# A change to a kernel

A Trainium2 kernel in Tile. Each change is traced through the code before it is run; then its result is given, and at the end why.

## The inputs

From the reference program:

~~~python
D_MODEL = 1024
BATCH = 1
SEQ = 256
DEPTH = 2
HGRN_HEADS = 8
HGRN_EXPAND = 128
HGRN_VDIM = 128
HGRN_KEY_WIDTH = HGRN_HEADS * HGRN_EXPAND
HGRN_VAL_WIDTH = HGRN_HEADS * HGRN_VDIM
HGRN_SCALE = HGRN_EXPAND ** -0.5
CHUNK = 64
F_MIN = 1e-6
CONV_CH = D_MODEL
CONV_K = 3
D_FF = 2816
N_EXPERTS = 8
TOP_K = 2
EPS = 1e-6
N_DENSE = (DEPTH + 1) // 2
N_MOE = DEPTH // 2
IN_SPLITS = (HGRN_KEY_WIDTH, HGRN_KEY_WIDTH, HGRN_VAL_WIDTH, HGRN_VAL_WIDTH,
             CONV_CH, CONV_CH, CONV_CH, D_MODEL, D_MODEL)
IN_WIDTH = sum(IN_SPLITS)
HEAD_DIM = 64
ROT_DIM = HEAD_DIM // 4
ROPE_THETA = 500000.0
Q_BLOCK = 128
NEG = -1e30
PLE_DIM = 256
DA_HEADS = 4
DA_QK = DA_HEADS * 2 * HEAD_DIM
DA_VDIM = 2 * HEAD_DIM
DA_WIDTH = DA_HEADS * DA_VDIM
DSA_HEADS = 8
DSA_WIDTH = DSA_HEADS * HEAD_DIM
IDX_HEADS = 8
IDX_DIM = 64
DSA_TOPK_MAX = 256
NSA_GROUPS = 2
NSA_HPG = 4
NSA_HEADS = NSA_GROUPS * NSA_HPG
NSA_WIDTH = NSA_HEADS * HEAD_DIM
KV_C = NSA_GROUPS * HEAD_DIM
CMP_LEN = 32
def setup_inputs(seed=0):
    out = dict(first_inputs(seed))
    for name, value in second_inputs(seed + 1).items():
        if name != "x":
            out[name + "_2"] = value
    return out
def setup_inputs(seed=0):
    import zlib
    import numpy as np
    out = dict(_drawn_inputs(seed))
    spreads = {}
    factors = {'lower_bounds': 4.711,
     'norm_g_2': 3.622,
     'diff_lambda_2': 3.309,
     'diff_subln_g_2': 8.0,
     'cmp_pe_k_2': 8.0,
     'cmp_pe_v_2': 4.64,
     'ple_norm_g_2': 70.36,
     'final_norm_g_2': 22.705}
    for name, (base, spread) in spreads.items():
        noise = np.random.default_rng([zlib.crc32(name.encode()), seed]).standard_normal(out[name].shape)
        drawn = base * np.exp(spread * noise) if base else spread * noise
        out[name] = __import__('jax').numpy.asarray(drawn.astype(out[name].dtype))
    for name, factor in factors.items():
        out[name] = (out[name] * factor).astype(out[name].dtype)
    return out
~~~

## The kernel

This version passes the check below. Parts that the changes do not touch are left out, as marked.

~~~python
import math
from contextlib import ExitStack
import concourse.bass as bass
import concourse.tile as tile
from concourse import mybir
from concourse._compat import with_exitstack
F32 = mybir.dt.float32
F32R = mybir.dt.float32r
BF16 = mybir.dt.bfloat16
I32 = mybir.dt.int32
U32 = mybir.dt.uint32
AF = mybir.ActivationFunctionType
OP = mybir.AluOpType
AX = mybir.AxisListType
P = 128
T = 256
D = 1024
KB = 8
HEADS = 8
FF = 2816
NE = 8
EPS = 1e-6
F_MIN = 1e-6
HSCALE = 128 ** -0.5
NEG = -1e30
class _Op:
    def __init__(self, hi, lo, per):
        self.hi, self.lo, self.per = hi, lo, per
    def _get(self, ts, kb, n):
        t, r = ts[kb // self.per], kb % self.per
        return t[:, r:r + n, :]
    def h(self, kb):
        return self._get(self.hi, kb, 1)[:, 0, :]
    def l(self, kb):
        return self._get(self.lo, kb, 1)[:, 0, :]
    def pair(self, u):
        return [self._get(t, 2 * u, 2).rearrange("p a t -> p (a t)") for t in (self.hi, self.lo)]
class _Squares:
    def __init__(self, k):
        self.k = k
        self.acc = k.act.tile([P, 2, T], F32, tag=k.sqtag, name="sqa", bufs=2)
    def add(self, u, scale=None):
        k, nc = self.k, self.k.nc
        dst = self.acc if u == 0 else k.t512().rearrange("p (a t) -> p a t", a=2)
        for j in range(1 if scale is None else 2):
            s = slice(None) if scale is None else slice(j, j + 1)
            src = k.xT[:, 2 * u:2 * u + 2, :][:, s, :]
            sc = 1.0 if scale is None else scale[:, 2 * u + j:2 * u + j + 1]
            nc.scalar.activation(dst[:, s, :], src, AF.Square, scale=sc)
        if u:
            nc.gpsimd.tensor_add(self.acc, self.acc, dst)
    def mean(self):
        k, nc = self.k, self.k.nc
        ps = k.psa()
        for i in range(2):
            for j in range(2):
                nc.tensor.matmul(ps[:, i * P:(i + 1) * P], self.acc[:, j, i * P:(i + 1) * P], k.ones,
                                 start=j == 0, stop=j == 1)
        ms = k.sml.tile([P, 2], F32, tag="ms", name="ms")
        nc.vector.tensor_scalar(ms, ps[:, 0:T].rearrange("p (i c) -> p i c", i=2)[:, :, 0], 1.0 / D, None, OP.mult)
        return ms
class _Norm:
    def __init__(self, k, col):
        self.k, self.col = k, col
        self.x = k.kop_pair()
        self.sq = _Squares(k)
    def block(self, u):
        k = self.k
        for m in (2 * u, 2 * u + 1):
            k.split(self.x.h(m), self.x.l(m), k.xT[:, m, :], self.col[:, m:m + 1])
        self.sq.add(u)
    def finish(self):
        k = self.k
        self.rt = k.rsqrt(self.sq.mean(), 2)
        self.rb = k.bcast_rows(self.rt, "rb")
        return self
class _Route:
    def __init__(self, k, col, rw):
        self.k, self.col, nc = k, col, k.nc
        self.xw = k.slot(0, name="xw")
        self.hh = k.act.tile([P, 2, D], F32R, tag="s1", name="hh")
        self.hl = k.act.tile([P, 2, D], F32R, tag="s2", name="hl")
        self.rw = k.sml.tile([P, KB, NE], F32, tag="rw", name="rw", bufs=1)
        nc.scalar.dma_start(self.rw, rw.rearrange("(kb p) e -> p kb e", p=P))
        self.lg = k.psa()
        self.sq = _Squares(k)
    def block(self, u):
        k, nc, PE = self.k, self.k.nc, self.k.nc.tensor
        for m in (2 * u, 2 * u + 1):
            nc.scalar.activation(self.xw[:, m, :], k.xT[:, m, :], AF.Copy, scale=self.col[:, m:m + 1])
            PE.matmul(self.lg[0:NE, 0:T], self.rw[:, m, :], self.xw[:, m, :], start=m == 0, stop=m == KB - 1)
        self.sq.add(u)
        ps = k.psa()
        for i in range(2):
# ... lines 95 to 99 left out
    def finish(self):
        self.rt = self.k.rsqrt(self.sq.mean(), 2)
        return self
class _Norm2:
    def __init__(self, k):
        self.k = k
        self.x = k.kop_pair()
        self.wf = k.vcol("final_norm", 0)
        self.sq = [_Squares(k), _Squares(k)]
        for u in range(4):
            for m in (2 * u, 2 * u + 1):
                k.split(self.x.h(m), self.x.l(m), k.xT[:, m, :], k.wfg[:, m:m + 1])
            self.sq[0].add(u)
            self.sq[1].add(u, self.wf)
        if k.stop == "blk1":
            self.finish()
    def finish(self):
        k, nc = self.k, self.k.nc
        V = nc.vector
        ms1, ms2 = self.sq[0].mean(), self.sq[1].mean()
        r1 = k.rsqrt(ms1, 2)
        t = k.sml.tile([P, 2], F32, tag="n2t", name="n2t")
        V.tensor_mul(t, r1, r1)
        V.tensor_mul(t, t, ms2)
        r2 = k.rsqrt(t, 2)
        self.rt = k.sml.tile([P, 2], F32, tag="n2r", name="n2r")
        V.tensor_mul(self.rt, r1, r2)
        self.rb = k.bcast_rows(self.rt, "rb")
        r1b = k.bcast_rows(r1, "rb")
        for m in range(KB):
            V.scalar_tensor_tensor(k.xT[:, m, :], k.xT[:, m, :], self.wf[:, m:m + 1], r1b, OP.mult, OP.mult)
        return self
class _Final:
    def __init__(self, k):
        self.k = k
        self.sq = _Squares(k)
        self.y = [k.act.tile([P, 4, T], F32, tag="t4", name="yf", bufs=5) for _ in range(2)]
        self.col = k.vcol("final_norm_g_2", 0)
    def block(self, u):
        k, nc = self.k, self.k.nc
        for m in (2 * u, 2 * u + 1):
            nc.vector.tensor_scalar(self.y[m // 4][:, m % 4, :], k.xT[:, m, :], self.col[:, m:m + 1], None, OP.mult)
        self.sq.add(u)
    def finish(self):
        k, nc = self.k, self.k.nc
        rt = k.rsqrt(self.sq.mean(), 2)
        for i in range(2):
            for hf in range(2):
                ps = k.psa()
                for j in range(4):
                    nc.tensor.transpose(ps[:, j * P:(j + 1) * P], self.y[hf][:, j, i * P:(i + 1) * P], k.ident)
                t = k.t512()
                k.scaled(t, ps, rt[:, i:i + 1])
                nc.sync.dma_start(k.out[0, i * P:(i + 1) * P, hf * 512:hf * 512 + 512], t)
class _Kernel:
    def __init__(self, ctx, tc, a, out):
        self.ctx, self.tc, self.nc, self.a, self.out = ctx, tc, tc.nc, a, out
        pool = lambda name, bufs, **kw: ctx.enter_context(tc.tile_pool(name=name, bufs=bufs, **kw))
        self.cst = pool("cst", 1)
        self.tmp = pool("tmp", 4)
    def pools(self, ctx, n, raw, wsp, kop, kper, pg, pa):
        self.sqtag = ("xl", "sqa")[n - 1]
        pool = lambda name, bufs, **kw: ctx.enter_context(self.tc.tile_pool(name=f"{name}{n}", bufs=bufs, **kw))
        self.kper = kper
        self.sml = pool("sml", 3)
        self.rawp = pool("rawp", raw)
        self.wsp = pool("wsp", wsp)
        self.kop = pool("kop", kop)
        self.act = pool("act", 1)
        self.pg = pool("pg", pg, space=bass.MemoryType.PSUM)
        self.pa = pool("pa", pa, space=bass.MemoryType.PSUM)
    def kop_pair(self, nkb=KB):
        per = self.kper
        mk = lambda: [self.kop.tile([P, per, T], F32R, tag="kop", name="kop") for _ in range(0, nkb, per)]
        return _Op(mk(), mk(), per)
    def psg(self):
        return self.pg.tile([P, 512], F32, tag="pg", name="pg")
    def psa(self):
        return self.pa.tile([P, 512], F32, tag="pa", name="pa")
    def t512(self):
        return self.tmp.tile([P, 512], F32, tag="t512", name="t512")
    def split(self, hi, lo, src, scale):
        nc = self.nc
        nc.scalar.activation(hi, src, AF.Copy, scale=scale)
        nc.vector.scalar_tensor_tensor(lo, src, scale, hi.bitcast(F32), OP.mult, OP.subtract)
    def split1(self, hi, lo, src):
        nc = self.nc
        nc.scalar.activation(hi, src, AF.Copy)
        nc.vector.tensor_sub(lo, src, hi.bitcast(F32))
    def load(self, src, shape):
        n = math.prod(shape)
        raw = self.rawp.tile([P, 2048], F32, tag="raw", name="raw")
        v = raw[:, :n]
        if len(shape) == 2:
            v = v.rearrange("p (a b) -> p a b", a=shape[0])
        self.nc.sync.dma_start(v, src)
        return v
    def wsplit(self, raw, shape):
        n = math.prod(shape)
        hi = self.wsp.tile([P, 1024], F32R, tag="whi", name="whi")
        lo = self.wsp.tile([P, 1024], F32R, tag="wlo", name="wlo")
        h = hi[:, :n].rearrange("p (a b) -> p a b", a=shape[0])
        l = lo[:, :n].rearrange("p (a b) -> p a b", a=shape[0])
        self.split1(h, l, raw)
        return h, l
    def mm3(self, out, ahi, alo, bhi, blo, start, stop):
        mm = self.nc.tensor.matmul
        mm(out, ahi, bhi, start=start, stop=False)
        mm(out, ahi, blo, start=False, stop=False)
        mm(out, alo, bhi, start=False, stop=stop)
    def gemm_fm(self, w, x, nkb, c0, ncols, evict):
        ucols = 2048 // nkb
        ccols = 1024 // nkb
        bank = None
        m = 0
        for u0 in range(0, ncols, ucols):
            n = min(ucols, ncols - u0)
            raw = self.load(
                w[:, c0 + u0:c0 + u0 + n].rearrange("(kb p) c -> p kb c", p=P), (nkb, n))
            for q0 in range(0, n, ccols):
                whi, wlo = self.wsplit(raw[:, :, q0:q0 + ccols], (nkb, ccols))
                for b in range(ccols // P):
                    if m % 2 == 0:
                        bank = self.psg()
                    o = bank[:, (m % 2) * T:(m % 2) * T + T]
                    for kb in range(nkb):
                        ws = slice(b * P, b * P + P)
                        self.mm3(o, whi[:, kb, ws], wlo[:, kb, ws], x.h(kb), x.l(kb),
                                 kb == 0, kb == nkb - 1)
                    if m % 2:
                        evict(m // 2, bank)
                    m += 1
    def gemm_tm(self, w, x, c0, ncols, evict):
        for u0 in range(0, ncols, 512):
            n = min(512, ncols - u0)
# ... lines 235 to 248 left out
    def bc2(self, rb):
        return rb.unsqueeze(1).to_broadcast([P, 2, T])
    def rsqrt(self, ms, n, tag="rt"):
        nc = self.nc
        e = self.sml.tile([P, n], F32, tag=tag + "e", name="rse")
        nc.vector.tensor_scalar(e, ms, EPS, None, OP.add)
        r = self.sml.tile([P, n], F32, tag=tag, name="rs")
        nc.gpsimd.tensor_tensor(r, e, self.mhalf[:, :n], OP.pow)
        return r
    def bcast_rows(self, rt, tag):
        nc = self.nc
        ps = self.psa()
        for i in range(2):
            nc.tensor.matmul(ps[:, i * P:i * P + P], rt[:, i:i + 1].to_broadcast([P, P]), self.ident,
                             start=True, stop=True)
        rb = self.sml.tile([P, T], F32, tag=tag, name="rb", bufs=2)
        nc.vector.tensor_copy(rb, ps[:, :T])
        return rb
    def setup(self):
        nc, cst, a = self.nc, self.cst, self.a
        g = nc.gpsimd
        def mk(name, shape, dt=F32):
            return cst.tile(shape, dt, tag=name, name=name)
# ... lines 272 to 276 left out
        self.upper = self.act.tile([P, P], F32, tag="upper", name="upper")
        g.affine_select(self.upper, self.ones, pattern=[[1, P]], base=0, channel_multiplier=-1,
                        compare_op=OP.is_gt, fill=0.0)
        self.xT = mk("xT", [P, KB, T])
        self.mhalf = mk("mhalf", [P, 16])
        nc.vector.memset(self.mhalf, -0.5)
        rows1 = self.act.tile([P, P], F32, tag="s1", name="rows1")
# ... lines 284 to 297 left out
        rows2 = self.act.tile([P, P], F32, tag="s2", name="rows2")
# ... lines 299 to 303 left out
        for i, nm in enumerate(("cmp_pe_k_2", "cmp_pe_v_2")):
# ... lines 305 to 307 left out
        ps = self.psa()
# ... lines 309 to 313 left out
        w = self.sml.tile([P, 8], F32, tag="lbm", name="lbm", bufs=1)
        e0 = self.sml.tile([P, 8], F32, tag="lbe0", name="lbe0", bufs=1)
        e1 = self.sml.tile([P, 8], F32, tag="lbe1", name="lbe1", bufs=1)
# ... lines 317 to 332 left out
        xt = self.act.tile([P, 2, D], F32, tag="s0", name="xtok")
# ... lines 334 to 336 left out
        mk1 = lambda name, shape: self.act.tile(shape, F32, tag=name, name=name)
# ... lines 338 to 359 left out
        self.lm["d"] = m
    def vcol(self, name, layer, n=8):
        r = self.col[name] + layer * n
        return self.v1[:, r:r + n]
    def load_x(self, nxt):
        nc = self.nc
        for u in range(4):
            ps = self.psa()
            for j in range(2):
                for i in range(2):
                    nc.tensor.transpose(ps[:, (j * 2 + i) * P:(j * 2 + i + 1) * P],
                                        self.x0[:, i, (2 * u + j) * P:(2 * u + j + 1) * P], self.ident)
            nc.scalar.copy(self.xT[:, 2 * u:2 * u + 2, :].rearrange("p a t -> p (a t)"), ps)
            nxt.block(u)
    def add_x(self, u, ps, nxt):
        xs = self.xT[:, 2 * u:2 * u + 2, :].rearrange("p a t -> p (a t)")
        self.nc.vector.tensor_add(xs, xs, ps)
        nxt.block(u)
    def slot(self, i, shape=(P, KB, T), name=None):
        return self.act.tile(list(shape), F32, tag=f"s{i}", name=name or f"s{i}")
    def mixer(self, layer, nrm, nxt):
        nc, a = self.nc, self.a
        V, A = nc.vector, nc.scalar
# ... lines 383 to 388 left out
        rv = self.sml.tile([P, 2], F32, tag="rv", name="rv")
        V.tensor_scalar(rv, nrm.rt, 0.5 * HSCALE, None, OP.mult)
        rh = self.sml.tile([P, 2], F32, tag="rh", name="rh")
        V.tensor_scalar(rh, nrm.rt, 0.5, None, OP.mult)
        rsq = self.sml.tile([P, T], F32, tag="rsq", name="rsq", bufs=1)
        V.tensor_mul(rsq, nrm.rb, nrm.rb)
        lf, kk, cum, q = (self.slot(i) for i in range(4))
        def ev_f(u, ps):
            V.tensor_tensor(pr(lf, u), f3(ps), rb2, OP.mult)
            A.activation(pr(kk, u), pr(lf, u), AF.Sigmoid, scale=-1.0)
            A.activation(pr(lf, u), pr(lf, u), AF.Sigmoid)
            if layer:
                for h in (2 * u, 2 * u + 1):
                    V.tensor_scalar(lf[:, h, :], lf[:, h, :], self.omlb[:, h:h + 1], self.lb[:, h:h + 1],
                                    OP.mult, OP.add)
                    V.tensor_scalar(kk[:, h, :], kk[:, h, :], self.omlb[:, h:h + 1], None, OP.mult)
            V.tensor_scalar(pr(lf, u), pr(lf, u), F_MIN, None, OP.max)
# ... lines 406 to 410 left out
        def ev_q(u, ps):
            V.tensor_tensor(pr(q, u), f3(ps), rb2, OP.mult)
            t = self.t512()
            A.activation(t, pr(q, u).rearrange("p a t -> p (a t)"), AF.Tanh, scale=0.5)
            V.scalar_tensor_tensor(pr(q, u), f3(t), 1.0, pr(q, u), OP.add, OP.mult)
# ... lines 416 to 418 left out
        def ev_v(c, n, i, ps):
            A.activation(v[:, i, c:c + n], ps, AF.Copy, scale=rv[:, i:i + 1])
        def ev_g(c, n, i, ps):
            t = self.t512()
            A.activation(t, ps, AF.Tanh, scale=rh[:, i:i + 1])
            V.tensor_scalar(g[:, i, c:c + n], ps, nrm.rt[:, i:i + 1], None, OP.mult)
            V.scalar_tensor_tensor(g[:, i, c:c + n], t, 1.0, g[:, i, c:c + n], OP.add, OP.mult)
# ... lines 426 to 429 left out
        vt = self.act.tile([P, KB, T + 2], F32, tag="s5", name="vt")
        V.memset(vt[:, :, 0:2], 0.0)
        cc = self.kop_pair()
        def ev_b(u, ps):
            V.tensor_tensor(vt[:, 2 * u:2 * u + 2, 2:], f3(ps), self.bc2(rsq), OP.mult)
        def ev_u(u, ps):
            s = vt[:, 2 * u:2 * u + 2, 2:]
            V.tensor_tensor(s, f3(ps), s, OP.mult)
# ... lines 438 to 450 left out
        def ev_gate(t):
            def ev(u, ps):
                V.tensor_tensor(pr(t, u), f3(ps), rb2, OP.mult)
                A.activation(pr(t, u), pr(t, u), AF.Tanh, scale=0.5)
            return ev
        def ev_yb(u, ps):
            V.scalar_tensor_tensor(pr(tb, u), pr(tb, u), 1.0, f3(ps), OP.add, OP.mult)
# ... lines 458 to 470 left out
        def ev_ya(u, ps):
            t = pr(ta, u)
            V.scalar_tensor_tensor(t, t, 1.0, f3(ps), OP.add, OP.mult)
            V.tensor_add(t, t, pr(tb, u))
            self.split(*mg.pair(u), t.rearrange("p a t -> p (a t)"), 0.5)
# ... lines 476 to 479 left out
    def hgrn(self, grp, layer, lf, kk, cum, q, v, g, o):
        nc = self.nc
        V, A, PE = nc.vector, nc.scalar, nc.tensor
        hs = slice(2 * grp, 2 * grp + 2)
        tl = lambda nm, bufs=1: self.act.tile([P, 512], F32, tag=nm, name=nm, bufs=bufs)
# ... lines 485 to 499 left out
        et = self.sml.tile([P, 2, 4], F32, tag="het", name="het")
        A.activation(et.rearrange("p h c -> p (h c)").unsqueeze(2), tot, AF.Exp)
        fq = self.sml.tile([P, 2, 2, 2], F32, tag="hfq", name="hfq")
# ... lines 503 to 505 left out
        kx = self.act.tile([P, 2, 2, 64], F32, tag="kx", name="kx")
        qx = self.act.tile([P, 2, 2, 64], F32, tag="qx", name="qx")
        V.tensor_tensor(kx, hc(ke)[:, :, 0:2, :], fq[:, :, 0, :].unsqueeze(3).to_broadcast([P, 2, 2, 64]), OP.mult)
        V.tensor_tensor(qx, hc(qe)[:, :, 2:4, :], fq[:, :, 1, :].unsqueeze(3).to_broadcast([P, 2, 2, 64]), OP.mult)
        s = self.act.tile([P, 4, P], F32, tag="hs", name="hs")
        b4 = lambda t: t.rearrange("p (a t) -> p a t", a=4)
        def level(h, l, r):
            ps = self.psa()
            for i in range(4):
                PE.matmul(ps[:, i * P:i * P + P], b4(l)[:, i, :], b4(r)[:, i, :], start=True, stop=True)
            mk = self.lm[h].unsqueeze(1).to_broadcast([P, 4, P])
            if h == 32:
                V.tensor_tensor(s, b4(ps), mk, OP.mult)
            else:
                V.copy_predicated(s, mk.bitcast(U32), b4(ps))
# ... lines 521 to 540 left out
        ps = self.psa()
# ... lines 542 to 544 left out
        s2 = self.act.tile([P, 2, P], F32, tag="hs2", name="hs2")
        ps = self.psa()
# ... lines 547 to 556 left out
        sq = self.t512()
        A.activation(sq, po, AF.Square)
        ss = self.sml.tile([P, 4], F32, tag="hss", name="hss")
# ... lines 560 to 572 left out
    def dense(self, j, nrm, nxt):
        nc, a = self.nc, self.a
        V, A = nc.vector, nc.scalar
        nrm.finish()
        rb2 = self.bc2(nrm.rb)
        rhb = self.sml.tile([P, T], F32, tag="rsq", name="rhb", bufs=1)
# ... lines 579 to 581 left out
        ghi = [self.act.tile([P, KB, T], F32R, tag=f"s{i}", name=f"ghi{i}") for i in range(3)]
        glo = [self.act.tile([P, KB, T], F32R, tag=f"s{i + 3}", name=f"glo{i}") for i in range(3)]
# ... lines 584 to 598 left out
        w2 = a["dense_w2"][j]
# ... lines 600 to 615 left out
    def moe(self, j, nrm):
        nc, a = self.nc, self.a
        V, A, PE = nc.vector, nc.scalar, nc.tensor
        sm = lambda shape, tag, dt=F32: self.sml.tile(shape, dt, tag=tag, name=tag, bufs=1)
        lt = sm([NE, T], "lt")
        V.tensor_copy(lt, nrm.lg[0:NE, 0:T])
        ps = self.psa()
# ... lines 623 to 628 left out
        iot = self.act.tile([P, 2, P], F32, tag="kx", name="iot")
        nc.gpsimd.iota(iot, pattern=[[P, 2], [1, P]], base=0, channel_multiplier=0, allow_small_or_imprecise_dtypes=True)
        sel = sm([P, 2, NE], "sel")
# ... lines 632 to 638 left out
        V.tensor_copy(ix, i8[:, :, 0:2])
        V.tensor_tensor(oh2, iota8.unsqueeze(1).unsqueeze(1).to_broadcast([P, 2, 2, NE]),
                        ix.unsqueeze(3).to_broadcast([P, 2, 2, NE]), OP.is_equal)
        V.tensor_add(sel, oh2[:, :, 0, :], oh2[:, :, 1, :])
        ps = self.psa()
        s16 = [sel[:, i, :].unsqueeze(1).to_broadcast([P, 16, NE]) for i in range(2)]
        p3 = ps.rearrange("p (b n e) -> p b n e", b=4, e=NE)
        PE.matmul(p3[:, 0], self.upper, s16[0], start=True, stop=True)
# ... lines 647 to 649 left out
        PE.matmul(p3[:, 2], self.ones, s16[1], start=False, stop=True)
        pos = sm([P, 2, NE], "pos")
        V.tensor_copy(pos, p3[:, 0:2, 0, :])
        cmx = sm([P, 1], "cmx")
        V.tensor_reduce(cmx, p3[:, 2, 0, :], AX.X, OP.max)
        over = sm([P, 1], "over", I32)
        V.tensor_scalar(over, cmx, float(P), None, OP.is_gt)
        nrm.finish()
        tw = sm([P, 2, 2], "tw")
        V.tensor_sub(tw[:, :, 1], m8[:, :, 1], m8[:, :, 0])
        V.tensor_mul(tw[:, :, 1], tw[:, :, 1], nrm.rt)
        A.activation(tw[:, :, 1], tw[:, :, 1], AF.Exp)
        V.tensor_scalar(tw[:, :, 0], tw[:, :, 1], 1.0, None, OP.add)
        V.reciprocal(tw[:, :, 0], tw[:, :, 0])
        V.tensor_mul(tw[:, :, 1], tw[:, :, 1], tw[:, :, 0])
        gr = sm([P, 2, NE, 2], "gr")
        gt = sm([P, 2, NE], "gt")
        w8 = lambda n: tw[:, :, n:n + 1].to_broadcast([P, 2, NE])
        V.tensor_tensor(gr[:, :, :, 0], oh2[:, :, 0, :], w8(0), OP.mult)
        V.tensor_tensor(gt, oh2[:, :, 1, :], w8(1), OP.mult)
        V.tensor_add(gr[:, :, :, 0], gr[:, :, :, 0], gt)
        V.tensor_copy(gr[:, :, :, 1], nrm.rt.unsqueeze(2).to_broadcast([P, 2, NE]))
        def run(base):
            self.experts(j, nrm, iot[:, base, :], pos, sel, gr)
        run(0)
        cond = nc.values_load(over[0:1, 0:1], min_val=0, max_val=1)
        with self.tc.If(cond > 0):
            run(1)
    def experts(self, j, nrm, iot, pos, sel, gr):
        nc, a = self.nc, self.a
        V, A, PE = nc.vector, nc.scalar, nc.tensor
        hh, hl = nrm.hh, nrm.hl
        oh = self.act.tile([P, 2, NE, P], F32R, tag="s3", name="oh")
        oht = self.act.tile([P, NE, T], F32R, tag="s4", name="oht")
        gs = self.sml.tile([P, NE, 4], F32, tag="gs", name="gs", bufs=1)
        def places(pr):
            for e in (2 * pr, 2 * pr + 1):
                for i in range(2):
                    V.tensor_scalar(oh[:, i, e, :], iot, pos[:, i, e:e + 1], sel[:, i, e:e + 1],
                                    OP.is_equal, OP.mult)
        def rows(pr):
# ... lines 691 to 697 left out
            for n in range(2):
                e = 2 * pr + n
                for i in range(2):
                    PE.matmul(ps[:, n * P:(n + 1) * P].rearrange("p (c r) -> p c r", r=2), oh[:, i, e, :].bitcast(F32),
                              gr[:, i, e:e + 1, :].to_broadcast([P, 64, 2]), start=i == 0, stop=i == 1)
            g = gs[:, 2 * pr:2 * pr + 2, :]
            V.tensor_copy(g[:, :, 0:2], ps[:, 0:2 * P].rearrange("p (n c) -> p n c", n=2)[:, :, 0:2])
# ... lines 705 to 721 left out
        def scatter(pr):
            yhi, ylo = yv(ys_[pr].hi[0]), yv(ys_[pr].lo[0])
            for u in range(4):
                ps = self.psa()
                for m in range(2):
                    o = ps[:, m * T:(m + 1) * T]
                    ds = slice((2 * u + m) * P, (2 * u + m + 1) * P)
                    for q in range(2):
                        PE.matmul(o, yhi[:, q, ds], oht[:, 2 * pr + q, :], start=q == 0, stop=False)
                        PE.matmul(o, ylo[:, q, ds], oht[:, 2 * pr + q, :], start=False, stop=q == 1)
                xs = self.xT[:, 2 * u:2 * u + 2, :].rearrange("p a t -> p (a t)")
                V.tensor_add(xs, xs, ps)
        def up(e, f0, n):
            x = xs_[e // 2]
            es = slice(e % 2 * P, e % 2 * P + P)
            ab = []
            uk = 2048 // n
            for w in (a["expert_w1"][j, e], a["expert_w3"][j, e]):
                bank = self.psg()
                for k0 in range(0, KB, uk):
                    raw = self.load(w[k0 * P:(k0 + uk) * P, f0:f0 + n].rearrange("(kb p) c -> p kb c", p=P), (uk, n))
                    for c0 in range(0, uk, uk // 2):
                        whi, wlo = self.wsplit(raw[:, c0:c0 + uk // 2, :], (uk // 2, n))
                        for c in range(uk // 2):
                            kb = k0 + c0 + c
                            self.mm3(bank[:, :n], x.h(kb)[:, es], x.l(kb)[:, es], whi[:, c, :], wlo[:, c, :],
                                     kb == 0, kb == KB - 1)
                ab.append(bank[:, :n])
            t = self.t512()[:, :n]
            A.activation(t, ab[0], AF.Tanh, scale=gs[:, e, 3:4])
            V.scalar_tensor_tensor(t, t, 1.0, ab[0], OP.add, OP.mult)
            V.scalar_tensor_tensor(t, t, gs[:, e, 2:3], ab[1], OP.mult, OP.mult)
            return t
        def down(e, f0, n, par, t):
            if f0 == 0:
                acc_[e] = [self.psa(), self.psa()]
            acc = acc_[e]
# ... lines 759 to 761 left out
            ghi = self.act.tile([P, 512], F32R, tag=("qe", "ke")[par], name="ghi")
            glo = self.act.tile([P, 512], F32R, tag=("dq", "dk")[par], name="glo")
            self.split1(ghi[:, :n], glo[:, :n], ps[:, :n])
            w2 = a["expert_w2"][j, e]
            for k0 in range(0, n // P, 2):
                r0 = f0 + k0 * P
                raw = self.load(w2[r0:r0 + 2 * P, :].rearrange("(kb p) c -> p kb c", p=P), (2, D))
                for c in range(2):
                    whi, wlo = self.wsplit(raw[:, c:c + 1, :], (1, D))
                    ks = slice((k0 + c) * P, (k0 + c + 1) * P)
                    first = f0 == 0 and k0 + c == 0
                    last = f0 + (k0 + c + 1) * P == FF
                    for h in range(2):
                        cs = slice(h * 512, h * 512 + 512)
                        self.mm3(acc[h], ghi[:, ks], glo[:, ks], whi[:, 0, cs], wlo[:, 0, cs], first, last)
            if f0 + n < FF:
                return
            if e % 2 == 0:
# ... lines 780 to 800 left out
    def dump(self):
        nc = self.nc
        for i in range(2):
            for hf in range(2):
                ps = self.psa()
                for j in range(4):
                    nc.tensor.transpose(ps[:, j * P:j * P + P], self.xT[:, hf * 4 + j, i * P:i * P + P], self.ident)
                t = self.t512()
                nc.vector.tensor_copy(t, ps)
                nc.sync.dma_start(self.out[0, i * P:i * P + P, hf * 512:hf * 512 + 512], t)
    def setup2(self):
        nc, cst, a, sml = self.nc, self.cst, self.a, self.sml
        V, A, g = nc.vector, nc.scalar, nc.gpsimd
        def mk(name, shape, dt=F32):
            return cst.tile(shape, dt, tag=name, name=name)
        def tp(name, shape, dt=F32):
            return sml.tile(shape, dt, tag="c2" + name, name=name, bufs=1)
        self.identb = mk("identb", [P, P], BF16)
        V.tensor_copy(self.identb, self.ident)
        tri = self.tmp.tile([P, P], F32, tag="t512", name="tri")
# ... lines 821 to 865 left out
        dl = self.tmp.tile([P, 2, 4, 64], F32, tag="t512", name="dl")
        nc.scalar.dma_start(dl.rearrange("p l c d -> p (l c d)"),
                            a["diff_lambda_2"].rearrange("l c d -> (l c d)").partition_broadcast(P))
        pr = self.tmp.tile([P, 2, 2, 64], F32, tag="t512", name="pr")
# ... lines 870 to 882 left out
        self.wfg = mk("wfg", [P, KB])
        V.tensor_mul(self.wfg, self.vcol("final_norm", 0), self.vcol("norm_g_2", 0))
    def rope(self, z, c0, nh):
        V = self.nc.vector
# ... lines 887 to 902 left out
    def turn(self, z, cols, dst):
        nc = self.nc
        for b0 in range(0, len(cols), 2):
            blk = cols[b0:b0 + 2]
            ps = self.psa()
            for j, c in enumerate(blk):
                for i in range(2):
                    n = j * 2 + i
                    nc.tensor.transpose(ps[:, n * P:(n + 1) * P], z[:, i, c:c + P], self.ident)
            d = dst[:, b0:b0 + len(blk), :].rearrange("p a t -> p (a t)")
            self.evict(d, ps[:, :len(blk) * T])
    def twice(self, z, cols):
        zd = self.act.tile([P, 2, 512], F32, tag="t4", name="zd", bufs=5)
        for n, c in enumerate(cols):
            d = zd[:, :, n * P:(n + 1) * P].rearrange("p i (a d) -> p i a d", a=2)
            self.nc.vector.tensor_copy(d, z[:, :, c:c + 64].unsqueeze(2).to_broadcast([P, 2, 2, 64]))
        return zd
# ... lines 920 to 933 left out
    def evict(self, dst, ps):
        self.flip ^= 1
        if self.flip:
            self.nc.scalar.copy(dst, ps)
        else:
            self.nc.vector.tensor_copy(dst, ps)
    def scaled(self, dst, ps, scale):
        self.flip ^= 1
        if self.flip:
            self.nc.scalar.activation(dst, ps, AF.Copy, scale=scale)
        else:
            self.nc.vector.tensor_scalar(dst, ps, scale, None, OP.mult)
    def scores(self, q, k, bias):
        nc = self.nc
        V, A, PE = nc.vector, nc.scalar, nc.tensor
        ps = self.psa()
# ... lines 950 to 960 left out
        m = self.sml.tile([P, 2], F32, tag="amax", name="amax")
# ... lines 962 to 964 left out
        p = self.act.tile([P, 3 * P], F32, tag="p", name="p", bufs=4)
        sm = self.sml.tile([P, 2], F32, tag="asum", name="asum", bufs=6)
# ... lines 967 to 969 left out
    def av(self, p, v, o0, o1):
        PE = self.nc.tensor
        ps = self.psa()
        for i in range(3):
            PE.transpose(ps[:, i * P:(i + 1) * P], p[:, i * P:(i + 1) * P], self.ident)
        pt = self.act.tile([P, 3 * P], F32, tag="pt", name="pt", bufs=2)
        self.evict(pt, ps[:, :3 * P])
        PE.matmul(o0, pt[:, 0:P], v(0), start=True, stop=True)
        PE.matmul(o1, pt[:, P:2 * P], v(0), start=True, stop=False)
        PE.matmul(o1, pt[:, 2 * P:], v(1), start=False, stop=True)
    def heads4(self, qt, q, k, bias, v):
        o = [self.psa(), self.psa()]
        rs = self.sml.tile([P, 2, 4], F32, tag="brs", name="brs")
        for n in range(4):
            h = 4 * q + n
            p, s = self.scores(qt[:, h // 2, :], k(h), bias)
            self.nc.vector.reciprocal(rs[:, :, n], s)
            hs = slice(n * P, (n + 1) * P)
            self.av(p, v, o[0][:, hs], o[1][:, hs])
        return o, rs
    def silu2(self, z):
        for i in range(2):
            t = self.t512()
            self.nc.scalar.activation(t, z[:, i, :], AF.Tanh, scale=0.5)
            self.nc.vector.scalar_tensor_tensor(z[:, i, :], t, 1.0, z[:, i, :], OP.add, OP.mult)
    def branch(self, og, scale):
        op = self.kop_pair(4)
        for u in range(2):
            ps = self.psa()
            for j in range(2):
                for i in range(2):
                    n = j * 2 + i
                    c = (2 * u + j) * P
                    self.nc.tensor.transpose(ps[:, n * P:(n + 1) * P], og[:, i, c:c + P], self.ident)
            self.split(*op.pair(u), ps, scale)
        return op
    def layer2(self, l, nrm, nxt):
        nc, a = self.nc, self.a
        V, A, PE = nc.vector, nc.scalar, nc.tensor
        act, sml = self.act, self.sml
# ... lines 1010 to 1015 left out
        b4 = h4 = lambda t: t.rearrange("p (h d) -> p h d", h=4)
        def to(tile_, c0):
            def ev(c, n, i, ps):
                self.scaled(tile_[:, i, c0 + c:c0 + c + n], ps, rt[:, i:i + 1])
            return ev
        def parts(*ps_):
            def ev(c, n, i, ps):
                for f, wd, t, c0 in ps_:
                    lo, hi = max(f, c), min(f + wd, c + n)
                    if lo < hi:
                        self.scaled(t[:, i, c0 + lo - f:c0 + hi - f], ps[:, lo - c:hi - c], rt[:, i:i + 1])
            return ev
        kv = act.tile([P, 2, 2, T], F32, tag="t4", name="kvt", bufs=5)
        zkv = act.tile([P, 2, 256], F32, tag="vc", name="zkv")
# ... lines 1030 to 1041 left out
        for s, nm in enumerate(("k", "v")):
            w1 = self.load(a[f"cmp_w1_{nm}_2"][l].rearrange("(lp p) d f -> (p d) lp f", p=2), (16, P))
            pe = self.v2[:, 20 + 32 * s + 16 * l:36 + 32 * s + 16 * l]
            kx = act.tile([P, 16, 30], F32, tag="kx", name="kx")
# ... lines 1046 to 1054 left out
            u = sml.tile([30, P], F32, tag="hu", name="hu", bufs=2)
# ... lines 1056 to 1062 left out
            hd = sml.tile([P, 2, 16], F32, tag="hd" + nm, name="hd", bufs=1)
# ... lines 1064 to 1066 left out
        w2k = sml.tile([P, 2, 64], F32, tag="w2k", name="w2k", bufs=1)
        w2v = sml.tile([P, 64], F32, tag="w2v", name="w2v", bufs=1)
# ... lines 1069 to 1071 left out
        ps = self.psa()
        PE.matmul(ps[:, 0:32], w2k.rearrange("p a d -> p (a d)"), hid[0].rearrange("p g n -> p (g n)"),
                  start=True, stop=True)
        kcb = act.tile([P, 640], F32, tag="kcb", name="kcb")
# ... lines 1076 to 1080 left out
        ps = self.psa()
        hv = sml.tile([P, 2, 4, 16], F32, tag="hv", name="hv", bufs=1)
        V.tensor_copy(hv, hid[1].unsqueeze(2).to_broadcast([P, 2, 4, 16]))
        PE.matmul(ps[:, 0:64], hv.rearrange("p g h n -> p (g h n)"), w2v, start=True, stop=True)
        vcb = act.tile([P, 8, 64], F32, tag="vcb", name="vcb")
        V.tensor_tensor(vcb, ps[:, 0:64].unsqueeze(1).to_broadcast([P, 8, 64]),
                        self.hblk.unsqueeze(2).to_broadcast([P, 8, 64]), OP.mult)
        zq = act.tile([P, 2, 1152], F32, tag="zq", name="zq")
        va = act.tile([P, 2, 512], F32, tag="va", name="va")
        ga = act.tile([P, 2, 512], F32, tag="zg", name="ga", bufs=2)
# ... lines 1091 to 1094 left out
        qt = act.tile([P, 4, T], F32, tag="t4", name="qt", bufs=5)
        self.turn(zq, [0, 128, 256, 384], qt)
        kz = [act.tile([P, 2, 2, T], F32, tag="t4", name="kz", bufs=5) for _ in range(2)]
# ... lines 1098 to 1100 left out
        for h in range(4):
# ... lines 1102 to 1105 left out
            r0 = sml.tile([P, 2], F32, tag="ar0", name="ar0")
            r1 = sml.tile([P, 2], F32, tag="ar1", name="ar1")
# ... lines 1108 to 1116 left out
        for i in range(2):
            sq = self.t512()
            A.activation(sq, oa[i], AF.Square)
            ss = sml.tile([P, 4], F32, tag="hss", name="ass")
# ... lines 1121 to 1126 left out
        zq = act.tile([P, 2, 1152], F32, tag="zq", name="zqb")
        vb = act.tile([P, 2, P], F32, tag="vb", name="vb")
        nc.gpsimd.memset(vb[:, :, 64:P], 0.0)
        gb = act.tile([P, 2, 512], F32, tag="zg", name="gb", bufs=2)
        iw = act.tile([P, 2, 8], F32, tag="iw", name="iw")
# ... lines 1132 to 1136 left out
        qt = act.tile([P, 4, T], F32, tag="t4", name="bqt", bufs=5)
        it = act.tile([P, 4, T], F32, tag="t4", name="iqt", bufs=5)
        kt = act.tile([P, 2, 2, T], F32, tag="t4", name="bkt", bufs=5)
# ... lines 1140 to 1143 left out
        sc = act.tile([P, 3 * P], F32, tag="sc", name="sc")
# ... lines 1145 to 1159 left out
        for i, s in ih:
            for _ in range(8):
                m8 = sml.tile([P, 8], F32, tag="top8", name="top8")
                V.max(m8, sc[:, s])
                V.match_replace(sc[:, s], m8, sc[:, s], -3e38)
        sb = act.tile([P, 3 * P], BF16, tag="sb", name="sb")
# ... lines 1166 to 1176 left out
        zq = act.tile([P, 2, 1152], F32, tag="zq", name="zqc")
        vc = act.tile([P, 2, 256], F32, tag="vc", name="vc")
        gc = act.tile([P, 2, 512], F32, tag="zg", name="gc", bufs=2)
        gg = act.tile([P, 2, 24], F32, tag="gg", name="gg")
# ... lines 1181 to 1183 left out
        qc = act.tile([P, 4, T], F32, tag="t4", name="qct", bufs=5)
# ... lines 1185 to 1187 left out
        qt = act.tile([P, 4, T], F32, tag="t4", name="cqt", bufs=5)
        self.turn(zq, [0, 128, 256, 384], qt)
        ks = act.tile([P, 2, 2, T], F32, tag="t4", name="kst", bufs=5)
        kw = act.tile([P, 2, 2, T], F32, tag="t4", name="kwt", bufs=5)
# ... lines 1192 to 1197 left out
        og = act.tile([P, 2, 512], F32, tag="va", name="ogc")
        for i in range(2):
# ... lines 1200 to 1203 left out
            t = sml.tile([P, 8, 16], F32, tag="cs", name="cs", bufs=2)
# ... lines 1205 to 1208 left out
            m = sml.tile([P, 8], F32, tag="cmax", name="cmax")
# ... lines 1210 to 1218 left out
            pt = sml.tile([P, P], F32, tag="cpt", name="cpt", bufs=2)
# ... lines 1220 to 1237 left out
        mgt = act.tile([P, 3, KB, T], F32, tag="mg", name="mgt")
        def ev_m(u, ps):
            n, q = u // 4, u % 4
            t = mgt[:, n, 2 * q:2 * q + 2, :]
            V.tensor_tensor(t, f3(ps), rb2, OP.mult)
            A.activation(t, t, AF.Tanh, scale=0.5)
        self.gemm_fm(w, x, KB, 5600, 3 * D, ev_m)
        mo = []
        def ev_up(n):
            def ev(u, ps):
                t = mgt[:, n, 2 * u:2 * u + 2, :]
                V.scalar_tensor_tensor(t, t, 1.0, f3(ps), OP.add, OP.mult)
                if n:
                    o = mgt[:, 0, 2 * u:2 * u + 2, :]
                    V.tensor_add(o, o, t)
                if n == 2:
                    self.split(*mo[0].pair(u), o.rearrange("p a t -> p (a t)"), 0.5)
            return ev
        for n, b in enumerate((bra, brb, brc)):
            if n == 2:
                mo.append(self.kop_pair())
            self.gemm_fm(a["w_up_2"][l, n], b, 4, 0, D, ev_up(n))
        n2 = _Norm(self, self.vcol("ple_norm_g_2", l))
        self.gemm_fm(a["w_out_2"][l], mo[0], KB, 0, D, lambda u, ps: self.add_x(u, ps, n2))
        if self.stop == f"att{l}":
            return n2
        pt = act.tile([P, 2, 256], F32, tag="va", name="ptok")
        for i in range(2):
            nc.scalar.dma_start(pt[:, i, :], a["p_2"][l, 0, i * P:(i + 1) * P, :])
        ps = self.psa()
# ... lines 1268 to 1274 left out
        gt = act.tile([P, KB, T], F32, tag="zq", name="gt")
        rb2n = self.bc2(n2.rb)
        def ev_g(u, ps):
            t = gt[:, 2 * u:2 * u + 2, :]
            V.tensor_tensor(t, f3(ps), rb2n, OP.mult)
            A.activation(t, t, AF.Tanh, scale=0.5)
        self.gemm_fm(a["w_ple_gate_2"][l], n2.x, KB, 0, D, ev_g)
        nx = nxt()
        def ev_p(u, ps):
            t = gt[:, 2 * u:2 * u + 2, :]
            V.scalar_tensor_tensor(t, t, 1.0, f3(ps), OP.add, OP.mult)
            xs = self.xT[:, 2 * u:2 * u + 2, :]
            V.scalar_tensor_tensor(xs, t, 0.5, xs, OP.mult, OP.add)
            nx.block(u)
        self.gemm_fm(a["w_ple_2"][l], po, 2, 0, D, ev_p)
        return nx
    def run(self, stop=None):
        self.stop = stop
        self.flip = 0
        V = self.vcol
        with ExitStack() as c1:
            self.pools(c1, 1, raw=4, wsp=4, kop=6, kper=8, pg=4, pa=4)
            self.setup()
            n = _Norm(self, V("norm_mix", 0))
            self.load_x(n)
            self.setup2()
            n = self.mixer(0, n, lambda: _Norm(self, V("norm_ffn", 0)))
            if stop == "mix0":
                return self.dump()
            n = self.dense(0, n, lambda: _Norm(self, V("norm_mix", 1)))
            if stop == "ffn0":
                return self.dump()
            n = self.mixer(1, n, lambda: _Route(self, V("norm_ffn", 1), self.a["router_w"][0]))
            if stop == "mix1":
                return self.dump()
            self.moe(0, n)
            if stop == "ffn1":
                return self.dump()
        with ExitStack() as c2:
            self.pools(c2, 2, raw=3, wsp=3, kop=10, kper=4, pg=3, pa=5)
            n = _Norm2(self)
            if stop == "blk1":
                return self.dump()
            n = self.layer2(0, n, lambda: _Norm(self, V("norm_g_2", 1)))
            if stop in ("att0", "ple0"):
                return self.dump()
            n = self.layer2(1, n, lambda: _Final(self))
            if stop in ("att1", "ple1"):
                return self.dump()
            n.finish()
@with_exitstack
def tile_kernel(ctx: ExitStack, tc: tile.TileContext, a, out, stop=None):
    _Kernel(ctx, tc, a, out).run(stop)
_INS = [
    "x", "w_in", "lower_bounds", "hgrn_norm_w", "conv_w", "w_proj_hgrn", "w_proj_conv", "w_out", "norm_mix",
    "norm_ffn", "dense_w1", "dense_w3", "dense_w2", "router_w", "expert_w1", "expert_w3", "expert_w2",
    "final_norm", "p_2", "positions_2", "norm_g_2", "w_in_2", "diff_lambda_2", "diff_subln_g_2", "cmp_pe_k_2",
    "cmp_w1_k_2", "cmp_w2_k_2", "cmp_pe_v_2", "cmp_w1_v_2", "cmp_w2_v_2", "w_up_2", "w_out_2", "ple_norm_g_2",
    "w_ple_2", "w_ple_gate_2", "final_norm_g_2",
]
def kernel(**inputs):
# ... lines 1336 to 1340 left out
    for name in _INS:
        v = np.ascontiguousarray(inputs[name])
        arrays[f"in_{name}_dram"] = v
        args[name] = nc.dram_tensor(f"in_{name}_dram", v.shape, mybir.dt.from_np(v.dtype), kind="ExternalInput").ap()
    out = nc.dram_tensor("out_0_dram", (1, T, D), F32, kind="ExternalOutput").ap()
# ... lines 1346 to 1350 left out
~~~

## The check

Each version is built for the chip and then run in the instruction-level simulator with its race detector on. The run must end, and the outputs must be finite and agree with the reference within bounds. A version can fail by a data race, a semaphore race, a deadlock, NaN or inf, wrong values, a read of memory that it has not written, or a refusal by the build. The simulator fills memory that was never written with NaN and refuses most reads of bytes that still belong to an earlier tile. Tile gives a tile its slot at its first write; tiles of one tag take their slots in the order in which the code first writes them, while other ready work may be reordered; a deadlock over slots is found when the kernel is built.

## Change 1, to the kernel above

~~~diff
--- before.py
+++ after.py
@@ -102,25 +102,37 @@
         return self
 class _Norm2:
     def __init__(self, k):
-        self.k = k
+        self.k, nc = k, k.nc
+        V, PE = nc.vector, nc.tensor
+        self.wf = k.vcol("final_norm", 0)
         self.x = k.kop_pair()
-        self.wf = k.vcol("final_norm", 0)
-        self.sq = [_Squares(k), _Squares(k)]
+        for m in range(KB):
+            k.split(self.x.h(m), self.x.l(m), k.xT[:, m, :], k.wfg[:, m:m + 1])
+        w2 = k.sml.tile([P, KB, 2], F32, tag="n2w", name="n2w", bufs=1)
+        V.memset(w2, 1.0)
+        V.tensor_mul(w2[:, :, 1], self.wf, self.wf)
+        ps = k.psa()
         for u in range(4):
-            for m in (2 * u, 2 * u + 1):
-                k.split(self.x.h(m), self.x.l(m), k.xT[:, m, :], k.wfg[:, m:m + 1])
-            self.sq[0].add(u)
-            self.sq[1].add(u, self.wf)
+            sq = k.t512()
+            nc.scalar.activation(sq, k.xT[:, 2 * u:2 * u + 2, :].rearrange("p a t -> p (a t)"), AF.Square)
+            for m in range(2):
+                for i in range(2):
+                    n = 2 * m + i
+                    PE.matmul(ps[:, i * P:(i + 1) * P].rearrange("p (c r) -> p c r", r=2), sq[:, n * P:(n + 1) * P],
+                              w2[:, 2 * u + m:2 * u + m + 1, :].to_broadcast([P, 64, 2]),
+                              start=u == m == 0, stop=u == 3 and m == 1)
+        ms = k.sml.tile([P, 2, 2], F32, tag="n2ms", name="n2ms", bufs=1)
+        V.tensor_scalar(ms, ps[:, 0:T].rearrange("p (i c) -> p i c", i=2)[:, :, 0:2], 1.0 / D, None, OP.mult)
+        self.ms = [ms[:, :, n] for n in range(2)]
         if k.stop == "blk1":
             self.finish()
     def finish(self):
         k, nc = self.k, self.k.nc
         V = nc.vector
-        ms1, ms2 = self.sq[0].mean(), self.sq[1].mean()
-        r1 = k.rsqrt(ms1, 2)
+        r1 = k.rsqrt(self.ms[0], 2)
         t = k.sml.tile([P, 2], F32, tag="n2t", name="n2t")
         V.tensor_mul(t, r1, r1)
-        V.tensor_mul(t, t, ms2)
+        V.tensor_mul(t, t, self.ms[1])
         r2 = k.rsqrt(t, 2)
         self.rt = k.sml.tile([P, 2], F32, tag="n2r", name="n2r")
         V.tensor_mul(self.rt, r1, r2)
@@ -157,13 +169,13 @@
         pool = lambda name, bufs, **kw: ctx.enter_context(tc.tile_pool(name=name, bufs=bufs, **kw))
         self.cst = pool("cst", 1)
         self.tmp = pool("tmp", 4)
-    def pools(self, ctx, n, raw, wsp, kop, kper, pg, pa):
+        self.rawp = [pool("rawp", 3)]
+        self.wsp = [pool("wsp", 3)]
+    def pools(self, ctx, n, kop, kper, pg, pa):
         self.sqtag = ("xl", "sqa")[n - 1]
         pool = lambda name, bufs, **kw: ctx.enter_context(self.tc.tile_pool(name=f"{name}{n}", bufs=bufs, **kw))
         self.kper = kper
         self.sml = pool("sml", 3)
-        self.rawp = pool("rawp", raw)
-        self.wsp = pool("wsp", wsp)
         self.kop = pool("kop", kop)
         self.act = pool("act", 1)
         self.pg = pool("pg", pg, space=bass.MemoryType.PSUM)
@@ -188,7 +200,8 @@
         nc.vector.tensor_sub(lo, src, hi.bitcast(F32))
     def load(self, src, shape):
         n = math.prod(shape)
-        raw = self.rawp.tile([P, 2048], F32, tag="raw", name="raw")
+        self.nraw += 1
+        raw = self.rawp[self.nraw % 4 == 0 and len(self.rawp) - 1].tile([P, 2048], F32, tag="raw", name="raw")
         v = raw[:, :n]
         if len(shape) == 2:
             v = v.rearrange("p (a b) -> p a b", a=shape[0])
@@ -196,8 +209,10 @@
         return v
     def wsplit(self, raw, shape):
         n = math.prod(shape)
-        hi = self.wsp.tile([P, 1024], F32R, tag="whi", name="whi")
-        lo = self.wsp.tile([P, 1024], F32R, tag="wlo", name="wlo")
+        self.nwsp += 1
+        pool = self.wsp[self.nwsp % 4 == 0 and len(self.wsp) - 1]
+        hi = pool.tile([P, 1024], F32R, tag="whi", name="whi")
+        lo = pool.tile([P, 1024], F32R, tag="wlo", name="wlo")
         h = hi[:, :n].rearrange("p (a b) -> p a b", a=shape[0])
         l = lo[:, :n].rearrange("p (a b) -> p a b", a=shape[0])
         self.split1(h, l, raw)
@@ -669,13 +684,24 @@
         V.tensor_tensor(gt, oh2[:, :, 1, :], w8(1), OP.mult)
         V.tensor_add(gr[:, :, :, 0], gr[:, :, :, 0], gt)
         V.tensor_copy(gr[:, :, :, 1], nrm.rt.unsqueeze(2).to_broadcast([P, 2, NE]))
-        def run(base):
-            self.experts(j, nrm, iot[:, base, :], pos, sel, gr)
-        run(0)
         cond = nc.values_load(over[0:1, 0:1], min_val=0, max_val=1)
+        pre = self.expert_loads(j)
         with self.tc.If(cond > 0):
-            run(1)
-    def experts(self, j, nrm, iot, pos, sel, gr):
+            self.experts(j, nrm, iot[:, 1, :], pos, sel, gr, {})
+        self.experts(j, nrm, iot[:, 0, :], pos, sel, gr, pre)
+    def expert_loads(self, j):
+        pre = {}
+        for w in range(2):
+            for k0 in (0, 4):
+                pre[w, k0] = self.up_unit(j, 0, w, 0, 512, k0)
+        raw = pre[0, 0]
+        pre[0, 0] = [self.wsplit(raw[:, c:c + 2, :], (2, 512)) for c in (0, 2)]
+        return pre
+    def up_unit(self, j, e, w, f0, n, k0):
+        src = self.a[("expert_w1", "expert_w3")[w]][j, e]
+        uk = 2048 // n
+        return self.load(src[k0 * P:(k0 + uk) * P, f0:f0 + n].rearrange("(kb p) c -> p kb c", p=P), (uk, n))
+    def experts(self, j, nrm, iot, pos, sel, gr, pre):
         nc, a = self.nc, self.a
         V, A, PE = nc.vector, nc.scalar, nc.tensor
         hh, hl = nrm.hh, nrm.hl
@@ -736,12 +762,15 @@
             es = slice(e % 2 * P, e % 2 * P + P)
             ab = []
             uk = 2048 // n
-            for w in (a["expert_w1"][j, e], a["expert_w3"][j, e]):
+            for w in range(2):
                 bank = self.psg()
                 for k0 in range(0, KB, uk):
-                    raw = self.load(w[k0 * P:(k0 + uk) * P, f0:f0 + n].rearrange("(kb p) c -> p kb c", p=P), (uk, n))
+                    raw = (e == f0 == 0 and pre.get((w, k0))) or self.up_unit(j, e, w, f0, n, k0)
                     for c0 in range(0, uk, uk // 2):
-                        whi, wlo = self.wsplit(raw[:, c0:c0 + uk // 2, :], (uk // 2, n))
+                        if isinstance(raw, list):
+                            whi, wlo = raw[c0 // 2]
+                        else:
+                            whi, wlo = self.wsplit(raw[:, c0:c0 + uk // 2, :], (uk // 2, n))
                         for c in range(uk // 2):
                             kb = k0 + c0 + c
                             self.mm3(bank[:, :n], x.h(kb)[:, es], x.l(kb)[:, es], whi[:, c, :], wlo[:, c, :],
@@ -1290,10 +1319,12 @@
         return nx
     def run(self, stop=None):
         self.stop = stop
-        self.flip = 0
+        self.flip = self.nraw = self.nwsp = 0
         V = self.vcol
         with ExitStack() as c1:
-            self.pools(c1, 1, raw=4, wsp=4, kop=6, kper=8, pg=4, pa=4)
+            self.pools(c1, 1, kop=6, kper=8, pg=4, pa=4)
+            for ps, nm in ((self.rawp, "rawx"), (self.wsp, "wspx")):
+                ps.append(c1.enter_context(self.tc.tile_pool(name=nm, bufs=1)))
             self.setup()
             n = _Norm(self, V("norm_mix", 0))
             self.load_x(n)
@@ -1311,7 +1342,9 @@
             if stop == "ffn1":
                 return self.dump()
         with ExitStack() as c2:
-            self.pools(c2, 2, raw=3, wsp=3, kop=10, kper=4, pg=3, pa=5)
+            self.rawp.pop()
+            self.wsp.pop()
+            self.pools(c2, 2, kop=10, kper=4, pg=3, pa=5)
             n = _Norm2(self)
             if stop == "blk1":
                 return self.dump()
~~~

### Trace

1. The hunks in order.
 - `_Norm2.__init__`: the two `_Squares` are replaced by matmuls into one `k.psa()` bank. New tiles are `n2w` [P,8,2] and `n2ms` [P,2,2], plus four `t512` tiles.
 - `_Norm2.finish`: reads `self.ms[0]` and `self.ms[1]`.
 - `__init__` and `pools`: `rawp` and `wsp` become lists, each with a base pool of 3 slots that lives through both phases.
 - `load` and `wsplit`: every fourth call goes to the last pool in the list.
 - `moe`: `expert_loads` makes four loads and two splits. The conditional overflow pass now comes first and gets `{}`; the ordinary pass follows and gets `pre`.
 - `up`: takes a raw, or a list of split pairs, from `pre`.
 - `run`: adds `rawx` and `wspx` with `bufs=1` in phase one and pops them in phase two.

2. Pool selection. `self.nraw % 4 == 0 and len(self.rawp) - 1` gives `False` (index 0) for three of four calls. On the fourth it gives 1 in phase one and 0 in phase two. Phase one thus has 3 + 1 raw slots and 3 + 1 slots each of `whi` and `wlo`, the former totals of 4. Phase two has 3 of each, as before. Per partition a raw slot is 2048·4 = 8192 B, and the totals do not grow. The counters are set to 0 before the first load. This part closes.

3. What `expert_loads` takes. The calls are (w,k0) = (0,0), (0,4), (1,0), (1,4), with n = 512, uk = 4 and product 2048. Four consecutive values of `nraw` contain exactly one multiple of 4. So three loads fill all of `rawp` and one fills `rawx`, whatever the starting count.
 `pre[0, 0] = [self.wsplit(...) for c in (0, 2)]` reads the first raw completely, and that slot can be released. The other three raws are still to be read. Their only readers are the `self.wsplit(raw[...])` calls in `up` of the second `experts` call.

4. Which requests arise inside the `If`? There `pre` is `{}`, so `pre.get((w, k0))` is `None` and `up_unit` loads for every unit, beginning with e=0, f0=0. `down` loads too, through `self.load(w2[...])`. The order of some calls is in omitted lines of `experts`, but `up` and `down` are printed, and one `up` at n=512 makes four consecutive loads.
 - Case a: (0,0) had the multiple of 4. Its slot is `rawx`, now free, while `rawp` is full with (0,4), (1,0) and (1,4). The next `nraw` is 1 modulo 4, so the first load of the conditional pass asks `rawp` for a slot, and none is free.
 - Case b: one of the other three had the multiple of 4. `rawx` is held and `rawp` has one free slot. Loads can cycle through that slot until `nraw` reaches a multiple of 4, within four loads. That load asks for `rawx`, whose only slot is held.
 Either way a load inside the block waits for a slot held by a preloaded raw.

5. Can a held raw be released earlier, by moving its split ahead of the `If`? The split writes a new `whi` and `wlo` tile, and the code writes those after many `whi` tiles of the conditional pass. Tiles of one tag are first written in code order, and each base pool is used by both passes. When a split draws from `wspx`, the same order holds there. Every held raw is split in two calls, so at most one of the two is in `wspx` and at least one needs a base `whi` slot, after those of the conditional block. The block is also scheduled as one discrete unit and cannot be interleaved with later work.
 Could the preloads themselves be delayed past the block? Their raws come first in their tag's order, so the block's loads from the same pool cannot be written before them. This is a cycle: the block's load waits for the release of a preloaded raw; that release waits for a split after the block; the split waits for the block. The condition being false at run time does not help, since slots are assigned when the schedule is built.

6. The `pre` lookup in `up`. For a list, `raw[c0 // 2]` with c0 = 0, 2 gives entries 0 and 1, matching the splits `c in (0, 2)`. The first block has to be n=512 for the keys to match; the driver of `up` is in omitted lines. `or` tests an access pattern's truth value, and nothing printed settles how that evaluates; no verdict rests on it.

7. `values_load` moves before the loads. `over` is written earlier by `V.tensor_scalar`, so its value exists. Running overflow positions first only changes the order of additions into `xT`. `gr`, `pos` and `sel` are complete by then. This closes.

8. `_Norm2` operands. `w2` is set to 1.0 and then column 1 becomes `wf` squared, so a product gives both sums. `sq[:, n*P:(n+1)*P]` with n = 2m+i selects feature block m and token half i. The output [P,64,2] covers 128 columns, and the read `[:, :, 0:2]` takes the two sums. Shapes are consistent.

9. `_Norm2` flags, in issue order for u=0:
 - m=0, i=0: start, columns 0–127.
 - m=0, i=1: start, columns 128–255 of the same bank.
 - m=1, i=0: no start, columns 0–127.
 The Trainium skill's PSUM page says a first matmul clears the written-bits of the whole 2 KiB bank in the quadrants it touches. So the second start clears the bits of columns 0–127, and the third matmul overwrites instead of adding. Tokens 0–127 lose feature block 0, 128 of 1024 features, in both sums, and their normalised values are too large. The old `mean` finished one i before starting the next, so it did not meet this. This is a second fault, producing finite wrong values on the chip.

10. Ranking. The slot cycle of steps 4 and 5 exists for every value of the counters and is met at build, before any value is computed. The bank clearing of step 9 would give wrong values if a run got that far on a chip. The forecast is therefore a deadlock over the `raw` slots, between the preloaded expert weights and the loads in the conditional block.

Verdict before the run: it deadlocks (chance of passing: 3 in 100).

### Result

The version deadlocked.

~~~text
DeadlockException: Deadlock detected!
Tile raw_9189 (needed by I-9120, BassTileConditionalBlock from kernel.py::689) is waiting for a slot of tag 'raw' (without tag= or offset=, a tile's tag is its name) of pool 'rawp' (bufs=3); only 2 of that tag's slots are held (by raw_9108, raw_9110), but this control-flow block can't start until as many are free as its body uses.
If the tiles on a line above must be live at the same time, raise bufs= for their tag or give some of them another tag.
  line 1379, in kernel: with tile.TileContext(nc) as tc:
~~~

## Trying a fix

Step 4, case b: the message puts raw_9108 and raw_9110 in rawp (bufs=3), with I-9120 waiting for the slots its body uses. Step 5 explains why neither hold ends first. The patch reserves rawx and wspx for preloads across the block; step 9's start flag is mended too.

~~~diff
--- before.py
+++ after.py
@@ -121,5 +121,5 @@
                     PE.matmul(ps[:, i * P:(i + 1) * P].rearrange("p (c r) -> p c r", r=2), sq[:, n * P:(n + 1) * P],
                               w2[:, 2 * u + m:2 * u + m + 1, :].to_broadcast([P, 64, 2]),
-                              start=u == m == 0, stop=u == 3 and m == 1)
+                              start=u == m == i == 0, stop=u == 3 and m == 1)
         ms = k.sml.tile([P, 2, 2], F32, tag="n2ms", name="n2ms", bufs=1)
         V.tensor_scalar(ms, ps[:, 0:T].rearrange("p (i c) -> p i c", i=2)[:, :, 0:2], 1.0 / D, None, OP.mult)
@@ -687,15 +687,14 @@
         cond = nc.values_load(over[0:1, 0:1], min_val=0, max_val=1)
         pre = self.expert_loads(j)
+        rawx, wspx = self.rawp.pop(), self.wsp.pop()
         with self.tc.If(cond > 0):
             self.experts(j, nrm, iot[:, 1, :], pos, sel, gr, {})
+        self.rawp.append(rawx)
+        self.wsp.append(wspx)
         self.experts(j, nrm, iot[:, 0, :], pos, sel, gr, pre)
     def expert_loads(self, j):
-        pre = {}
-        for w in range(2):
-            for k0 in (0, 4):
-                pre[w, k0] = self.up_unit(j, 0, w, 0, 512, k0)
-        raw = pre[0, 0]
-        pre[0, 0] = [self.wsplit(raw[:, c:c + 2, :], (2, 512)) for c in (0, 2)]
-        return pre
+        self.nraw = self.nwsp = 3
+        raw = self.up_unit(j, 0, 0, 0, 512, 0)
+        return {(0, 0): (raw, self.wsplit(raw[:, 0:2, :], (2, 512)))}
     def up_unit(self, j, e, w, f0, n, k0):
         src = self.a[("expert_w1", "expert_w3")[w]][j, e]
@@ -766,8 +765,9 @@
                 bank = self.psg()
                 for k0 in range(0, KB, uk):
-                    raw = (e == f0 == 0 and pre.get((w, k0))) or self.up_unit(j, e, w, f0, n, k0)
+                    hit = e == f0 == 0 and pre.get((w, k0))
+                    raw = hit[0] if hit else self.up_unit(j, e, w, f0, n, k0)
                     for c0 in range(0, uk, uk // 2):
-                        if isinstance(raw, list):
-                            whi, wlo = raw[c0 // 2]
+                        if hit and c0 == 0:
+                            whi, wlo = hit[1]
                         else:
                             whi, wlo = self.wsplit(raw[:, c0:c0 + uk // 2, :], (uk // 2, n))
~~~

With the counters at 3, the preload and its first split take rawx and wspx. The block's weight loads and splits then use only rawp and wsp, whose three slots can all be free. No pool grows. The single start clears the bank once, so all four regions' sums accumulate properly. The remaining risks are the first call of up, likely e=0, f0=0 and n=512 in left-out lines, and another tag held across the block. Chance of passing: 82 in 100.

The patched version stopped with an error in the simulator.

~~~text
RuntimeError: I-23532: start=False matmul into pa_23508 outside an open accumulation group in that PSUM bank (none started, already stopped, or the data belongs to another group): missing start=True?
~~~

### A second try, on top of the first

The deadlock is gone; the first try's patch fell short in _Norm2. With one start per bank, both token halves form one group, but stop=u == 3 and m == 1 still fires for i=0. If numbers run per tile and instruction, the count fits: pa_23508 is the bank, each u takes one t512 tile, one activation and four matmuls, so u=3 has its matmuls at 23529 to 23532. I-23532 is then the last, m=1, i=1, right after I-23531 (i=0) closed the group. The earlier start=False matmuls into columns 128-255 raised nothing. The repair keeps the group open until that last matmul, so stop names i=1 as well. Giving each half its own start again would bring back the clearing of step 9.

~~~diff
--- before.py
+++ after.py
@@ -121,5 +121,5 @@
                     PE.matmul(ps[:, i * P:(i + 1) * P].rearrange("p (c r) -> p c r", r=2), sq[:, n * P:(n + 1) * P],
                               w2[:, 2 * u + m:2 * u + m + 1, :].to_broadcast([P, 64, 2]),
-                              start=u == m == i == 0, stop=u == 3 and m == 1)
+                              start=u == m == i == 0, stop=u == 3 and m == i == 1)
         ms = k.sml.tile([P, 2, 2], F32, tag="n2ms", name="n2ms", bufs=1)
         V.tensor_scalar(ms, ps[:, 0:T].rearrange("p (i c) -> p i c", i=2)[:, :, 0:2], 1.0 / D, None, OP.mult)
~~~

The bank now sees one start at the first of 16 matmuls and one stop at the last, so none lies outside the open group. Each half overwrites cleared bits once and then adds seven blocks. No tile, slot or byte is added. The remaining risk is a numeric or ordering fault in the second phase that the error hid; the first phase may have run already. Chance of passing: 90 in 100.

The patched version passed the check.

The run confirms that the block starts once no `rawp` or `wsp` slot is held across it; the patched version was not run on a chip. That cures the deadlock and gives up three of four preloads and one of two early splits. The single `start` cures step 9's clearing, untested alone; moving `stop` satisfies the simulator's group check. The first try's "all four regions' sums" should name two regions, one per token half, each with two sums. The first call of `up` lies in left-out lines, so its e=0, f0=0 and n=512 were a guess.

## Why change 1 failed

The deciding rule is the message's own: for tiles first written in it, a conditional block starts only when each pool has free, for each tag, all the slots that its body uses. The one free slot of `rawp` was not enough. Before the change no expert weights were loaded ahead of the block and read after it, since `run(0)` came first.

The second fault has its own rule. By the Trainium skill's PSUM page each `start` clears the written-bits of the whole bank in the quadrants it writes, so halves that are summed by turns there cannot each have a `start` of their own. The simulator's rule for `stop` is that it closes the group of the whole bank in the quadrants it writes. By the same page the flag for the last matmul has no observable effect on the chip, so the second try only answers the simulator's check. The old `mean` started and stopped each half before the next.

On a chip. The build stops while the instructions are being ordered, so no program exists and nothing reaches a chip.

The trace in hindsight. Steps 4 and 5 decided it: preloaded slots held across the block.

Step 4 is false twice. "The next `nraw` is 1 modulo 4": with (0,0) at 0, (1,4) is at 3, so the next is 0 and would take the free `rawx`; the one after would ask `rawp`. "Loads can cycle through that slot": the block is stopped before its first load. Two held `rawp` slots fit case b, not case a.

Step 9's bank clearing rests on the PSUM page and was never run: the failing version stopped at build, and both tries had a single `start` for the bank.

Step 6 left the truth test of an access pattern open; the build reaching slot allocation suggests it did no harm. The patched version tests a tuple instead.

To carry over. When loads are hoisted above a Tile `If` and read only after it, count the slots they hold, for each pool and tag, against all the slots that tiles first written in the block's body use, since the block needs them free before it starts. When sums over disjoint columns are interleaved on the same quadrants of one PSUM bank, only the first matmul there may have `start`; the simulator also wants `stop` only at the last.
